# A change to a kernel

A Trainium2 kernel in raw Bass. Each change is traced through the code before it is run; then its result is given, and at the end why.

## The inputs

From the reference program:

~~~python
D_MODEL = 2048
BATCH = 1
SEQ = 512
DEPTH = 1
DEC_BATCH = 8
DEC_SEQ = 16
PAST_LEN = 128
CHUNK = 64
SSM_WIDTH = D_MODEL // 2
SSM_GROUP = 16
SSM_GROUPS = SSM_WIDTH // SSM_GROUP
SSM_STATE = 64
HEAD_DIM = 64
N_HEADS = (D_MODEL // 2) // HEAD_DIM
N_KV_HEADS = max(1, N_HEADS // 8)
GQA_GROUP = N_HEADS // N_KV_HEADS
ATTN_WIDTH = N_HEADS * HEAD_DIM
KV_WIDTH = N_KV_HEADS * HEAD_DIM
WINDOW = 128
BAND_CHUNKS = -(-WINDOW // CHUNK)
SCALE = HEAD_DIM ** -0.5
N_BUCKETS = 32
MAX_DISTANCE = 128
EPS = 1e-6
IN_WIDTH = 2 * SSM_WIDTH + 2 * ATTN_WIDTH + 2 * KV_WIDTH + 2 * D_MODEL
SPLITS = (SSM_WIDTH,
          2 * SSM_WIDTH,
          2 * SSM_WIDTH + ATTN_WIDTH,
          2 * SSM_WIDTH + ATTN_WIDTH + KV_WIDTH,
          2 * SSM_WIDTH + ATTN_WIDTH + 2 * KV_WIDTH,
          2 * SSM_WIDTH + 2 * ATTN_WIDTH + 2 * KV_WIDTH,
          2 * SSM_WIDTH + 2 * ATTN_WIDTH + 2 * KV_WIDTH + D_MODEL)
kernel_name = "hybrid_s5_swa_sink_stream_step"
~~~

The reference program's inputs, by name, type and shape:

~~~text
x_prompt: float32 [1, 512, 2048]
x_sample: float32 [8, 16, 2048]
cache_k: float32 [1, 8, 128, 2, 64]
cache_v: float32 [1, 8, 128, 2, 64]
state_ssm_re: float32 [1, 8, 64, 64]
state_ssm_im: float32 [1, 8, 64, 64]
norm_gain: float32 [1, 2048]
w_in: float32 [1, 2048, 8448]
ssm_a_re: float32 [1, 64, 64]
ssm_a_im: float32 [1, 64, 64]
ssm_log_dt: float32 [1, 64]
ssm_b_re: float32 [1, 64, 64, 16]
ssm_b_im: float32 [1, 64, 64, 16]
ssm_c_re: float32 [1, 64, 16, 64]
ssm_c_im: float32 [1, 64, 16, 64]
ssm_d: float32 [1, 1024]
w_glu: float32 [1, 1024, 1024]
b_glu: float32 [1, 1024]
q_gain: float32 [1, 64]
k_gain: float32 [1, 64]
attn_sinks: float32 [1, 16]
rel_bias: float32 [32, 16]
w_out_a: float32 [1, 1024, 2048]
w_out_b: float32 [1, 1024, 2048]
w_o: float32 [1, 2048, 2048]
~~~

## The kernel

This version passes the check below. Parts that the changes do not touch are left out, as marked.

~~~python
from contextlib import ExitStack
import concourse.bass as bass
from concourse import mybir
F32 = mybir.dt.float32
F32R = mybir.dt.float32r
ALU = mybir.AluOpType
ACT = mybir.ActivationFunctionType
AX = mybir.AxisListType
ds = bass.ds
P = 128
D = 2048
KT = D // P
PROMPT, SB, ST = 512, 8, 16
TOK = PROMPT + SB * ST
HALF = TOK // 2
TT = TOK // P
WB = 512
W = 1024
HT = W // P
GROUPS, CH, NS = 64, 16, 64
PAIRS = GROUPS // 2
STEP = 8
NCH = TOK // STEP
PCH = PROMPT // STEP
BLK = 8
HD, QC, BAND, PAD = 64, 64, 192, 128
SKEYS = PAD + ST
KVW = PAD + TOK
SCALE = HD ** -0.5
EPS = 1e-6
# ... lines 31 to 33 left out
U_K, U_V, U_Q, U_Z, U_G, U_GLU, U_OUT, U_WO = 8, 9, 10, 18, 34, 66, 70, 86
TWO_PI = 6.283185307179586
ROUND = 12582912.0
# ... lines 37 to 42 stand in the diff
        self.eng, self.sem, self.base, self.n = eng, sem, 0, 0
    def inc(self, ins):
        ins.then_inc(self.sem, 1)
        self.n += 1
    def wait(self):
        self.eng.wait_ge(self.sem, self.base + self.n)
    def loop(self, i, per):
        self.start = self.base + self.n
        self.base, self.n, self.per = self.start + i * per, 0, per
    def end(self, count):
        assert self.n == self.per, (self.n, self.per)
        self.base, self.n = self.start + self.per * count, 0
def build(nc, xT, gain, wts, cst, onehot, rel_tab, sinks, sinks_s, a_re, a_im, log_dt, b_re, b_im, c_re, c_im,
# ... lines 56 to 61 left out
    q_scr = dram("q_scr", (16, HD, TOK))
    k_scr = dram("k_scr", (2, HD, KVW))
    v_scr = dram("v_scr", (KVW, P))
# ... lines 65 to 72 left out
    def at(name, off, shape, dt=F32):
        return nc.alloc_sbuf_tensor_at(name, shape, dt, offset=SBUF0 + 4 * off)
    X, M, R, T, E, S = 0, 20480, 30720, 43008, 48128, 50688
# ... lines 76 to 92 left out
    powers = at("powers", M, [P, BLK, 2, 2, (STEP + 1) * CH])
    bT = at("bT", M + 4608, [P, BLK, 2, P])
    kk = at("kk", M + 6656, [P, 2, P])
# ... lines 96 to 120 left out
    raw = [at(f"raw{i}", R + 2048 * i, [P, D]) for i in range(2)]
    w_hi = [at(f"w_hi{i}", R + 4096 + 4096 * i, [P, D], F32R) for i in range(2)]
# ... lines 123 to 129 stand in the diff
    bim = at("bim", T + 3328, [P, PAIRS, CH])
    cre = at("cre", T + 3840, [P, PAIRS, CH])
# ... lines 132 to 143 left out
    Eb = [at(f"E{i}", E + 640 * i, [P, TOK]) for i in range(4)]
    Yb = [at(f"Y{t}", E + WB * t, [P, WB]) for t in range(TT)]
    rinv = at("rinv", S, [P, TOK])
# ... lines 147 to 153 stand in the diff
    def small(name, shape):
        nonlocal small_at
# ... lines 156 to 159 left out
    qgc = small("qgc", [P, 1])
    kgc = small("kgc", [P, 1])
# ... lines 162 to 174 left out
    tab = small("tab", [32, 16])
    diag = small("diag", [P, CH])
# ... lines 177 to 183 stand in the diff
        ps = ctx.enter_context(nc.psum_tensor("ps", [P, 8, 512], F32))
        x_loaded = [sem(f"x_loaded{k}") for k in range(KT)]
# ... lines 186 to 188 left out
        w_hi_done, w_split = sem("w_hi_done"), sem("w_split")
# ... lines 190 to 192 left out
        proj_done, half_done, acc_free = sem("proj_done"), sem("half_done"), sem("acc_free")
# ... lines 194 to 200 left out
        mats_ready = sem("mats_ready")
        kk_ready, kk_copied, kk_sum = sem("kk_ready"), sem("kk_copied"), sem("kk_sum")
# ... lines 203 to 211 stand in the diff
        v_ready, v_evac = sem("v_ready"), [sem(f"v_evac{p}") for p in range(2)]
# ... lines 213 to 239 left out
        def halves(t):
            return t.rearrange("p (h n) -> p h n", h=2)
        def tiles(*parts):
            return [t[:, k, :] for t in parts for k in range(t.shape[1])]
        x_tiles = tiles(x_hi), tiles(x_lo)
# ... lines 245 to 268 left out
        def _(spe):
            def load(n, slot):
                spe.dma_start(raw[slot][:], wts[ds(n, 1)].rearrange("a p n -> (a p) n")).then_inc(w_loaded[slot], 16)
# ... lines 272 to 276 left out
            for q in range(4):
                if q < 3:
                    spe.wait_ge(part_split, 2 * q + 1)
                else:
                    spe.wait_ge(w_split, 1)
                spe.dma_start(raw[0][:, quarter(q)], wts[2][:, quarter(q)]).then_inc(part_loaded[8 + q], 16)
            for t, src in ((tab, rel_tab), (hot, onehot)):
                spe.dma_start(t[:], src).then_inc(small_loaded, 16)
            spe.wait_ge(w_split, 2)
# ... lines 286 to 292 stand in the diff
                              log_dt[g2:g2 + 1, :].broadcast_to([64, PAIRS])).then_inc(ssm_loaded, 16)
                spe.dma_start(sk[64 * g2:64 * g2 + 64, :], sinks[g2:g2 + 1, :].broadcast_to([64, 8])).then_inc(ssm_loaded, 16)
            for h in range(8):
                spe.dma_start(skS[16 * h:16 * h + 16, :], sinks_s[h:h + 1, :].broadcast_to([16, 2])).then_inc(ssm_loaded, 16)
            def next_unit(n, p):
                spe.wait_ge(w_split, n - 1)
# ... lines 299 to 373 left out
        def _(pe):
            def k_tile(outs, p, k, k0, nk, act_tiles):
                c = (k0 + k) * P
                hi, lo = act_tiles
# ... lines 378 to 384 left out
            def product(outs, p, k0, nk, act_tiles, before=None):
                for k in range(nk):
                    if before is not None:
# ... lines 388 to 397 stand in the diff
                    last = nc.tensor.matmul(ps[:, bank + h, 0:HALF], weights[:], src[:, h * HALF:(h + 1) * HALF],
                                            start=True, stop=True)
                return last
            def parts_of_unit2(k):
                if k in (0, 4, 8):
                    pe.wait_ge(part_split, 6 + k // 4 + 1)
                if k == 12:
                    pe.wait_ge(w_split, 3)
            for k in range(KT):
                for p in range(2):
# ... lines 408 to 413 left out
                    if k == KT - 1:
                        last.then_inc(proj_done, 1)
# ... lines 416 to 418 left out
            nc.tensor.matmul(ps[0:16, 6, 0:RELW], tab[:], hot[:], start=True, stop=True).then_inc(rel_ready, 1)
# ... lines 420 to 494 stand in the diff
                    pe.wait_ge(v_evac[b % 2], b // 2)
                for j in range(4):
                    for g2 in range(2):
                        for ri in range(2):
                            col = (2 * (j % 2) + ri) * NCH
                            last = nc.tensor.matmul(ps[64 * g2:64 * g2 + 64, 4 + 2 * (b % 2) + j // 2, col:col + NCH],
# ... lines 501 to 510 stand in the diff
                for g in range(8):
                    out = ps[:, 6 + g % 2, (g // 2) * NCH:(g // 2 + 1) * NCH]
# ... lines 513 to 515 left out
            def scores(c, kv):
                pe.wait_ge(qk_loaded, 128 * c + 64 * kv + 64)
# ... lines 518 to 529 left out
            def weigh(bank):
                for keys, pt in ((Vm, PTm), (Vt, PTt)):
                    for par in range(2):
                        last = nc.tensor.matmul(
                            ps[64 * par:64 * par + 64, bank, 0:256].rearrange("p (j q) -> p j q", j=4), keys[:],
                            pt[:].rearrange("k (j a q) -> k j a q", j=4, a=2)[:, :, par, :],
                            start=keys is Vm, stop=keys is Vt)
# ... lines 537 to 552 stand in the diff
                weigh(4)
                turn()
                pe.wait_ge(smp_loaded, 80 * c + 80)
                for kv in range(2):
                    last = nc.tensor.matmul(ps[:, 5, kv * SKEYS:(kv + 1) * SKEYS],
# ... lines 558 to 564 stand in the diff
                for kv in range(2):
# ... lines 566 to 573 left out
                for kv in range(2):
                    for keys, pt in ((Vsm, PTsm), (Vst, PTst)):
                        for par in range(2):
                            last = nc.tensor.matmul(
# ... lines 578 to 580 left out
                                start=keys is Vsm, stop=keys is Vst)
# ... lines 582 to 592 stand in the diff
            glu_unit(U_GLU + 1, 1)
            glu_unit(U_GLU + 2, 0)
# ... lines 595 to 601 stand in the diff
                ready = (lambda k: pe.wait_ge(bra_split, k + 1)) if first else None
                product(acc4(p, 1), p, HT, HT, bra_tiles, ready).then_inc(proj_done, 1)
# ... lines 604 to 608 left out
            def wo_tile(p, k, t):
                hi, lo = mix_tiles[0][k][:, P * t:P * t + P], mix_tiles[1][k][:, P * t:P * t + P]
# ... lines 611 to 616 left out
            def wo_unit(b, kg):
                n = U_WO + 4 * b + kg
# ... lines 619 to 630 stand in the diff
                else:
                    rest = range(4 * kg, 4 * kg + 4)
                for k in rest:
                    if b == 0:
                        pe.wait_ge(mix_split, k + 1)
                    for t in range(TT):
                        if b and k == 0:
                            pe.wait_ge(y_free, TT * (b - 1) + t + 1)
# ... lines 639 to 646 left out
        def _(act):
            def A(out, in_, func, **kw):
                return nc.scalar.activation(out, in_, func, **kw)
            def load(out, src, s):
                act.dma_start(out, src).then_inc(s, 16)
            def hi(n, p, k):
                act.wait_ge(w_loaded[p], 16 * k + 16 * p - 16)
                act.wait_ge(proj_done, n - 1)
                A(w_hi[p][:], raw[p][:], ACT.Copy).then_inc(w_hi_done, 1)
# ... lines 656 to 685 left out
            act.wait_ge(x_split, KT)
            act.wait_ge(x_sq, KT)
            for p in range(2):
                act.wait_ge(proj_done, p + 1)
                A(halves(u_raw[p][:]), acc(p), ACT.Copy).then_inc(acc_free, 1)
            def root(var, count):
# ... lines 692 to 697 stand in the diff
            act.wait_ge(rel_ready, 1)
            A(fsb[:], ps[0:16, 6, 0:RELW], ACT.Copy).then_inc(rel_copied, 1)
            def store_u(n, p, i, split=True):
                if split:
                    hi(n + 2, p, i + 1)
                act.wait_ge(acc_free, n + 1)
                act.dma_start(u_scr[ds(n, 1)].rearrange("a p n -> (a p) n"), Eb[p][:]).then_inc(u_stored[p], 16)
            def kk_evac(i):
# ... lines 706 to 722 stand in the diff
                              kk[:]).then_inc(blk_stored, 16)
            for p in range(2):
                act.wait_ge(u_first, p + 1)
                act.dma_start(u_scr[p], Eb[p][:]).then_inc(u_stored[p], 16)
            hi(4, 0, 2)
            act.wait_ge(ssm_loaded, SSM * 16)
            A(sp["dt"][:], sp["dt"][:], ACT.Exp).then_inc(par_act, 1)
            act.wait_ge(par_dve, 1)
            A(sp["mag"][:], sp["arg"][:], ACT.Exp).then_inc(par_act, 1)
            act.wait_ge(par_dve, 2)
            A(sp["sn"][:], sp["rs"][:], ACT.Sin).then_inc(par_act, 1)
# ... lines 734 to 808 stand in the diff
                if b == 4:
                    gate_z(1, 0)
                act.wait_ge(v_ready, b + 1)
                if b % 2 == 0:
                    A(V_part(b), V_psum(b), ACT.Copy).then_inc(v_evac[0], 1)
# ... lines 814 to 987 left out
        def _(dve):
            v = nc.vector
            st = Steps(dve, dve_step)
            for k in range(KT):
# ... lines 992 to 996 left out
                if k:
                    if k > 1:
                        st.wait()
                    ins = v.tensor_tensor(ssum[:], ssum[:], sq[k % 2][:], ALU.add)
# ... lines 1001 to 1005 left out
            def tt(out, a, b, op):
                st.inc(v.tensor_tensor(out, a, b, op))
            def ts(out, a, c1, c2, o1, o2=None):
                st.inc(v.tensor_scalar(out, a, c1, c2, o1, o2) if o2 is not None else v.tensor_scalar(out, a, c1, None, o1))
            def inverse_root(var, count):
                dve.wait_ge(root_ready, count + 1)
                st.inc(v.reciprocal(sq[0][:], sq[0][:]))
                st.wait()
                dve.wait_ge(var_ready, count + 1)
                tt(sq[1][:], var[:], sq[0][:], ALU.mult)
                st.wait()
                tt(sq[1][:], sq[1][:], sq[0][:], ALU.mult)
                st.wait()
                ts(sq[1][:], sq[1][:], -0.5, 1.5, ALU.mult, ALU.add)
# ... lines 1020 to 1029 stand in the diff
                    return row(t).unsqueeze(2).to_broadcast([P, BLK, CH])
                def bc4(t):
# ... lines 1032 to 1048 left out
                for g2 in range(2):
                    r = slice(64 * g2, 64 * g2 + 64)
# ... lines 1051 to 1056 stand in the diff
                    nxt = power(k + 1)
                    tt(nxt[:, :, :, 0], pt1[:, :, :, 0], pt2[:, :, :, 1], ALU.add)
                    ins = v.tensor_tensor(nxt[:, :, :, 1], pt1[:, :, :, 1], pt2[:, :, :, 0], ALU.subtract)
# ... lines 1060 to 1062 left out
                    else:
                        ins.then_inc(mats_ready, 1)
            def skip_term(i):
                tt(dI[:], diag[:].unsqueeze(1).broadcast_to([P, 2, CH]), dsk[:, 2 * i:2 * i + 2].unsqueeze(2).to_broadcast([P, 2, CH]),
                   ALU.mult)
                dve.wait_ge(kk_copied, i + 1)
                st.wait()
                v.tensor_tensor(kk[:, :, 0:CH], kk[:, :, 0:CH], dI[:], ALU.add).then_inc(kk_sum, 1)
# ... lines 1071 to 1074 left out
            def evac_u(n, p, i):
                dve.wait_ge(proj_done, n + 1)
                dve.wait_ge(u_stored[p], 16 * i)
                scale_u(p, acc(p)).then_inc(acc_free, 1)
# ... lines 1079 to 1145 left out
            ts(nskS[:], skS[:], -1.0, None, ALU.mult)
# ... lines 1147 to 1206 stand in the diff
                tt(rc1[:], src, lr8[:], ALU.mult)
                tt(rc2[:], src, li8[:], ALU.mult)
                st.wait()
                tt(rc1[:], rc1[:], V[:, :, :, ds(c, 1)].rearrange("p j r o -> p j (r o)"), ALU.add)
                st.wait()
                tt(dst, rc1[:], rc2[:, :, ::-1], ALU.add)
# ... lines 1213 to 1221 stand in the diff
                dve.wait_ge(v_ready, b + 1)
                v.tensor_copy(V_part(b), V_psum(b)).then_inc(v_evac[1], 1)
# ... lines 1224 to 1346 left out
                tt(za, za, G_t[m].rearrange("p (s k) -> p s k", s=STEP), ALU.mult)
# ... lines 1348 to 1354 stand in the diff
                for t in BRB_AT[m]:
# ... lines 1356 to 1361 left out
            def mix(i, m, p):
                dve.wait_ge(proj_done, U_OUT + m + 1)
                dve.wait_ge(gate_loaded[p], 32 * i + 32)
# ... lines 1365 to 1371 stand in the diff
                dve.wait_ge(mix_hi_done, t + 1)
# ... lines 1373 to 1385 left out
            for b in range(4):
                for t in range(TT):
                    if t < TT - 1:
                        dve.wait_ge(y_tile, (TT - 1) * b + t + 1)
                    else:
                        dve.wait_ge(proj_done, U_WO + 4 * b + 4)
                    dve.wait_ge(res_loaded[t], 16 * b + 16)
                    v.tensor_tensor(Yb[t][:], ps[:, t, :], Yb[t][:], ALU.add).then_inc(y_free, 1)
def skew(flat, rows, width):
# ... lines 1395 to 1401 stand in the diff
    import concourse.bacc as bacc
# ... lines 1403 to 1409 left out
    w_in = units(a["w_in"][0], KT, 66)
# ... lines 1411 to 1417 stand in the diff
        return np.moveaxis(t, 0, 2).reshape((P, PAIRS) + t.shape[3:])
    cst = np.zeros((3, P, P), np.float32)
    cst[0] = np.eye(P)
    cst[1] = np.kron(np.eye(2), np.ones((HD, HD)))
    cst[2, :, 0:CH] = np.tile(np.eye(CH), (8, 1))
# ... lines 1423 to 1455 left out
    def kv(t):
        t = t.reshape(2, HD, 2 * P)
# ... lines 1458 to 1463 stand in the diff
~~~

## The check

Each version is built for the chip and then run in the instruction-level simulator with its race detector on. The run must end, and the outputs must be finite and agree with the reference within bounds. A version can fail by a data race, a semaphore race, a deadlock, NaN or inf, wrong values, a read of memory that it has not written, or a refusal by the build. The simulator fills memory that was never written with NaN and refuses most reads of bytes that still belong to an earlier tile.

## Change 1, to the kernel above

~~~diff
--- before.py
+++ after.py
@@ -37,6 +37,9 @@
 PI_IN = 3.1415925
 SBUF0 = 16512
 C_AT = (8, 11, 13, 16)
+NTOK = 10
+SSM_BANK = (6, 7, 5, 6)
+KV_BANK = (0, 1, 4, 2, 3)
 BRB_AT = ((), (), (0, 1), (2, 3), (4, 5), (6, 7), (), ())
 class Steps:
     def __init__(self, eng, sem):
@@ -123,7 +126,7 @@
     w_lo = [at(f"w_lo{i}", R + 6144 + 4096 * i, [P, D], F32R) for i in range(2)]
     sq = [at(f"sq{i}", T + 640 * i, [P, TOK]) for i in range(2)]
     ssum = at("ssum", T + 1280, [P, TOK])
-    k_norm = at("k_norm", T + 1280, [P, TOK])
+    k_norm = at("k_norm", T + 640, [P, TOK])
     sp = {n: at(f"sp_{n}", T + 1920 + 32 * i, [P, PAIRS]) for i, n in enumerate(
         "are aim dt arg mag ang t k ks r rc rs sn cs den lr li nr cr ci x1 x2 p2r p2i p4r p4i y1 y2".split())}
     bre = at("bre", T + 2816, [P, PAIRS, CH])
@@ -147,7 +150,6 @@
     Qp = at("Qp", S + 640, [P, 4, QC])
     Hst = at("Hst", S + 1152, [P, 8, NCH])
     ident = at("ident", S + 1792, [P, P])
-    bones = at("bones", S + 1920, [P, P])
     lr8 = at("lr8", S + 2048, [P, PAIRS, 2])
     li8 = at("li8", S + 2112, [P, PAIRS, 2])
     small_at = S + 2176
@@ -177,7 +179,11 @@
     zeros = at("zeros", E + 2056, [P, P])
     fsb = at("fsb", E + 2184, [16, RELW])
     ones = at("ones", E, [P, P])
-    vN = at("vN", E + 1920, [P, 5, P])
+    kvb = at("kvb", E + 1280, [P, TT, 2 * P])
+    q_tok = [at(f"q_tok{i}", (E, T + 2560)[i], [P, TT, WB]) for i in range(2)]
+    sq_tok = [at(f"sq_tok{i}", (T + 1280, M + 9344)[i], [P, WB]) for i in range(2)]
+    hvar, hroot, htmp = [at(n, T + 1792 + 40 * i, [P, 8 * TT]) for i, n in enumerate(("hvar", "hroot", "htmp"))]
+    rt = at("rt", T + 1912, [P, TT])
     with ctx:
         def sem(name):
             return ctx.enter_context(nc.semaphore(name))
@@ -203,9 +209,12 @@
         bt_ready, bt_copied = sem("bt_ready"), sem("bt_copied")
         blk_stored, c_stored = sem("blk_stored"), sem("c_stored")
         u_stored = [sem(f"u_stored{p}") for p in range(2)]
-        sq_done, norm_ready, normed = sem("sq_done"), sem("norm_ready"), sem("normed")
         var_ready, root_ready = sem("var_ready"), sem("root_ready")
-        v_trans, v_copied = sem("v_trans"), sem("v_copied")
+        tok_ready, tok_var, tok_root, tok_scale = sem("tok_ready"), sem("tok_var"), sem("tok_root"), sem("tok_scale")
+        tok_tile, tok_free = sem("tok_tile"), sem("tok_free")
+        sq_done, sq_read, hvar_ready, hroot_ready = sem("sq_done"), sem("sq_read"), sem("hvar_ready"), sem("hroot_ready")
+        k_normed, k_turned, k_copied = sem("k_normed"), sem("k_turned"), sem("k_copied")
+        q_normed, q_turned, q_copied = sem("q_normed"), sem("q_turned"), sem("q_copied")
         k_stored, v_stored, q_stored = sem("k_stored"), sem("v_stored"), [sem(f"q_stored{p}") for p in range(2)]
         pads_stored = sem("pads_stored")
         u_loaded, bst_loaded = sem("u_loaded"), [sem(f"bst_loaded{p}") for p in range(2)]
@@ -286,7 +295,7 @@
             load(3, 1)
             for t, src in ((sp["are"], a_re), (sp["aim"], a_im), (bre, b_re), (bim, b_im), (cre, c_re),
                            (cim, c_im), (dsk, dskip), (bcol, bglu), (qgc, qg), (kgc, kg),
-                           (ident, cst[0]), (bones, cst[1]), (diag, cst[2][:, 0:CH])):
+                           (ident, cst[0]), (diag, cst[2][:, 0:CH])):
                 spe.dma_start(t[:], src).then_inc(ssm_loaded, 16)
             for g2 in range(2):
                 spe.dma_start(sp["dt"][64 * g2:64 * g2 + 64, :],
@@ -388,10 +397,12 @@
                         before(k)
                     last = k_tile(outs, p, k, k0, nk, act_tiles)
                 return last
-            def in_unit(n, p, before=None, whole=True):
+            def in_unit(n, p, before=None, whole=True, free=None):
                 if whole:
                     pe.wait_ge(w_split, n + 1)
-                pe.wait_ge(acc_free, n - 1)
+                if free is None:
+                    free = n - 1
+                pe.wait_ge(acc_free, free)
                 product(acc(p), p, 0, KT, x_tiles, before).then_inc(proj_done, 1)
             def sum_squares(src, bank, weights):
                 for h in range(2):
@@ -420,75 +431,131 @@
             pe.wait_ge(ssum_done, 1)
             pe.wait_ge(prep, 2)
             sum_squares(ssum, 4, ones).then_inc(ss_ready, 1)
+            for t in range(TT):
+                last = nc.tensor.matmul(ps[:, 7, t:t + 1], ssum[:, P * t:P * t + P], ones[:, 0:1], start=True, stop=True)
+            last.then_inc(tok_ready, 1)
             def ssm_mats(i):
                 pe.wait_ge(mats_ready, i + 1)
                 for jj in range(2):
                     for ri in range(2):
                         for q in range(4):
                             j = 4 * jj + q
-                            last = nc.tensor.matmul(ps[32 * q:32 * q + 32, 4, jj * P:(jj + 1) * P],
+                            last = nc.tensor.matmul(ps[32 * q:32 * q + 32, 5, jj * P:(jj + 1) * P],
                                                     bdiag[:, j, ri, :], powers[:, j, 0, ri, 0:P],
                                                     start=(ri == 0), stop=(ri == 1))
                 last.then_inc(kk_ready, 1)
-                for half in range(2):
-                    if half:
+                for part in range(4):
+                    if part == 2:
                         pe.wait_ge(kk_copied, i + 1)
-                    for j in range(4):
+                    if part == 3:
+                        pe.wait_ge(bt_copied, 4 * i + 1)
+                    for j in range(2):
                         for ri in range(2):
-                            s = 2 * j + ri
-                            last = nc.tensor.transpose(ps[:, (6, 4)[half] + s // 4, (s % 4) * P:(s % 4 + 1) * P],
-                                                       powers[:, 4 * half + j, 1, ri, 0:P], ident[:])
+                            last = nc.tensor.transpose(ps[:, SSM_BANK[part], (2 * j + ri) * P:(2 * j + ri + 1) * P],
+                                                       powers[:, 2 * part + j, 1, ri, 0:P], ident[:])
                     last.then_inc(bt_ready, 1)
             in_unit(2, 0, parts_of_unit2, False)
             in_unit(3, 1)
             in_unit(4, 0)
             in_unit(5, 1)
+            in_unit(6, 0)
             pe.wait_ge(ssm_loaded, SSM * 16)
             pe.wait_ge(rel_copied, 1)
             pe.wait_ge(var_ready, 1)
+            pe.wait_ge(tok_var, 1)
             ssm_mats(0)
-            in_unit(6, 0)
             in_unit(7, 1)
-            pe.wait_ge(bt_copied, 2)
-            ssm_mats(1)
-            in_unit(U_K, 0)
-            in_unit(U_V, 1)
-            pe.wait_ge(bt_copied, 4)
-            ssm_mats(2)
-            def k_and_v(k):
+            def tok_product(out, p, k, t, c, width):
+                hi, lo = x_tiles[0][k][:, P * t:P * t + P], x_tiles[1][k][:, P * t:P * t + P]
+                for act, w in ((hi, w_hi), (hi, w_lo), (lo, w_hi)):
+                    last = nc.tensor.matmul(out, act, w[p][:, c:c + width],
+                                            start=(k == 0 and act is hi and w is w_hi),
+                                            stop=(k == KT - 1 and act is lo))
+                return last
+            def kv_tile(k, t):
+                return tok_product(ps[:, KV_BANK[t], 0:2 * P], k // 8, k, t, k % 8 * 2 * P, 2 * P)
+            pe.wait_ge(acc_free, 7)
+            for g in range(2):
+                pe.wait_ge(w_split, U_K + g + 1)
+                if g == 0:
+                    for k in range(6):
+                        for t in range(3):
+                            kv_tile(k, t)
+                    pe.wait_ge(acc_free, 8)
+                    for k in range(6):
+                        for t in range(3, TT):
+                            kv_tile(k, t)
+                for k in range(8 * g if g else 6, 8 * g + 8):
+                    if k == 13:
+                        pe.wait_ge(bt_copied, 4)
+                        ssm_mats(1)
+                    for t in range(TT):
+                        last = kv_tile(k, t)
+                        if k == KT - 1 and t < TT - 1:
+                            last.then_inc(tok_tile, 1)
+                last.then_inc(proj_done, 1)
+            def turn_k():
+                pe.wait_ge(bt_copied, 8)
+                pe.wait_ge(k_normed, 1)
+                for t in range(TT):
+                    last = nc.tensor.transpose(ps[:, 5 + t // 4, (t % 4) * P:(t % 4 + 1) * P], kvb[:, t, 0:P], ident[:])
+                last.then_inc(k_turned, 1)
+            def turn_q(b, first):
+                pe.wait_ge(q_normed, TT * b + TT)
+                pe.wait_ge(q_copied, 4 * b + first)
+                for t in range(TT):
+                    for r in range(2):
+                        out = ps[:, 5 + r, P * t:P * t + P] if t < 4 else ps[:, 7, P * r:P * r + P]
+                        last = nc.tensor.transpose(out, q_tok[b][:, t, P * (first + r):P * (first + r) + P], ident[:])
+                last.then_inc(q_turned, 1)
+            def q_before(b, k):
+                if b == 0:
+                    if k == 5:
+                        turn_k()
+                    if k == 9:
+                        pe.wait_ge(k_copied, 1)
+                        ssm_mats(2)
+                else:
+                    if k == 5:
+                        pe.wait_ge(bt_copied, 12)
+                        ssm_mats(3)
+                    if k == 10:
+                        pe.wait_ge(bt_copied, 16)
+                        turn_q(0, 0)
+                    if k == 13:
+                        turn_q(0, 2)
+            for b in range(2):
+                for k in range(KT):
+                    n, p = U_Q + 4 * b + k // 4, k // 4 % 2
+                    if k % 4 == 0:
+                        pe.wait_ge(w_split, n + 1)
+                    q_before(b, k)
+                    for i in range(TT):
+                        t = KV_BANK[i] if b == 0 and k == 0 else i
+                        if k == 0:
+                            pe.wait_ge(tok_free, TT * b + i + 1)
+                        last = tok_product(ps[:, t, :], p, k, t, (k % 4) * WB, WB)
+                        if k == KT - 1 and t < TT - 1:
+                            last.then_inc(tok_tile, 1)
+                    if k % 4 == 3:
+                        last.then_inc(proj_done, 1)
+            def last_turns(k):
                 if k == 2:
-                    pe.wait_ge(bt_copied, 6)
-                    pe.wait_ge(sq_done, 1)
-                    sum_squares(Eb[2], 4, bones).then_inc(norm_ready, 1)
-                    pe.wait_ge(acc_free, U_V + 1)
-                    for j in range(5):
-                        last = nc.tensor.transpose(ps[:, 6 + j // 4, (j % 4) * P:(j % 4 + 1) * P],
-                                                   Eb[1][:, j * P:(j + 1) * P], ident[:])
-                    last.then_inc(v_trans, 1)
-            def squares_of(j):
-                def before(k):
-                    if k == 4:
-                        pe.wait_ge(bt_copied, 8)
-                        for p in range(2):
-                            pe.wait_ge(sq_done, j + p + 2)
-                            pe.wait_ge(var_ready, j + p + 1)
-                            sum_squares(Eb[2 + p], 4 + 2 * p, bones).then_inc(norm_ready, 1)
-                return before
-            in_unit(U_Q, 0, k_and_v)
-            in_unit(U_Q + 1, 1)
-            pe.wait_ge(var_ready, 2)
-            pe.wait_ge(v_copied, 2)
-            ssm_mats(3)
-            with pe.Fori(1, 4) as i:
-                in_unit(U_Q + 2 * i, 0, squares_of(2 * i - 2))
-                in_unit(U_Q + 2 * i + 1, 1)
-            in_unit(U_Z, 0, squares_of(6))
-            in_unit(U_Z + 1, 1)
+                    turn_q(1, 0)
+                if k == 6:
+                    turn_q(1, 2)
+            pe.wait_ge(tok_free, 2 * TT + 2)
+            in_unit(U_Z, 0, free=8)
+            pe.wait_ge(tok_free, 2 * TT + 4)
+            in_unit(U_Z + 1, 1, last_turns, free=8)
+            def z_unit(n, p):
+                in_unit(n, p, free=n - 1 - NTOK)
             pe.wait_ge(u_loaded, 16 * 8)
-            pe.wait_ge(normed, 9)
+            pe.wait_ge(q_copied, 8)
+            pe.wait_ge(tok_free, 3 * TT)
             for b in range(8):
                 if b == 4:
-                    in_unit(U_Z + 2, 0)
+                    z_unit(U_Z + 2, 0)
                 if b % 2 == 0:
                     pe.wait_ge(bst_loaded[b // 2 % 2], 16 * (b // 4 + 1))
                 if b >= 2:
@@ -501,10 +568,10 @@
                                                     Bst[b // 2 % 2][:, 4 * (b % 2) + j, ri, 64 * g2:64 * g2 + 64],
                                                     U[:, 2 * (4 * b + j) + g2, :], start=True, stop=True)
                 last.then_inc(v_ready, 1)
-            in_unit(U_Z + 3, 1)
+            z_unit(U_Z + 3, 1)
             with pe.Fori(2, 8) as i:
                 for p in range(2):
-                    in_unit(U_Z + 2 * i + p, p)
+                    z_unit(U_Z + 2 * i + p, p)
             def y_unit(c):
                 pe.wait_ge(y_loaded, 272 * c + 272)
                 pe.wait_ge(h_staged, 64 * c + 64)
@@ -537,16 +604,16 @@
                 last.then_inc(pv_done, 1)
             with pe.Fori(0, 8) as c:
                 n = U_G + 4 * c
-                in_unit(n, 0)
+                z_unit(n, 0)
                 y_unit(c)
                 pe.wait_ge(o_copied, 3 * c + 1)
                 scores(c, 0)
-                in_unit(n + 1, 1)
+                z_unit(n + 1, 1)
                 pe.wait_ge(gelu_done, c + 1)
                 pe.wait_ge(probs, 3 * c + 1)
                 turn()
                 scores(c, 1)
-                in_unit(n + 2, 0)
+                z_unit(n + 2, 0)
                 pe.wait_ge(pt_copied, 3 * c + 1)
                 pe.wait_ge(probs, 3 * c + 2)
                 pe.wait_ge(vb_loaded, 64 * c + 32)
@@ -558,7 +625,7 @@
                                             Qs[:, 8 * kv:8 * kv + 8, :].rearrange("p a q -> p (a q)"),
                                             Ks[:, kv, :], start=True, stop=True)
                 last.then_inc(scored, 1)
-                in_unit(n + 3, 1)
+                z_unit(n + 3, 1)
                 pe.wait_ge(pt_copied, 3 * c + 2)
                 pe.wait_ge(probs, 3 * c + 3)
                 smp = Sb[:].rearrange("p j s -> p (j s)")
@@ -582,11 +649,11 @@
                 last.then_inc(pv_done, 1)
             def glu_unit(n, p, first=False):
                 pe.wait_ge(w_split, n + 1)
-                pe.wait_ge(acc_free, n - 1)
+                pe.wait_ge(acc_free, n - 1 - NTOK)
                 ready = (lambda k: pe.wait_ge(g_split, k + 1)) if first else None
                 product(acc4(p, 0), p, 0, HT, g_tiles, ready).then_inc(half_done, 1)
                 if first:
-                    pe.wait_ge(acc_free, n)
+                    pe.wait_ge(acc_free, n - NTOK)
                 product(acc4(p, 1), p, HT, HT, g_tiles).then_inc(proj_done, 1)
             glu_unit(U_GLU, 0, True)
             pe.wait_ge(o_copied, 25)
@@ -595,7 +662,7 @@
             glu_unit(U_GLU + 3, 1)
             def out_unit(n, p, first=False):
                 pe.wait_ge(w_split, n + 1)
-                pe.wait_ge(acc_free, n - 1)
+                pe.wait_ge(acc_free, n - 1 - NTOK)
                 if first:
                     pe.wait_ge(brb_split, HT)
                 product(acc4(p, 0), p, 0, HT, brb_tiles)
@@ -619,12 +686,12 @@
                 p = kg % 2
                 pe.wait_ge(w_split, n + 1)
                 if b == 0 and kg == 0:
-                    pe.wait_ge(acc_free, U_WO - 1)
+                    pe.wait_ge(acc_free, U_WO - 1 - NTOK)
                     for k in range(2):
                         pe.wait_ge(mix_split, k + 1)
                         for t in range(4):
                             wo_tile(p, k, t)
-                    pe.wait_ge(acc_free, U_WO)
+                    pe.wait_ge(acc_free, U_WO - NTOK)
                     for k in range(2):
                         last = wo_tile(p, k, 4)
                     rest = range(2, 4)
@@ -692,6 +759,8 @@
                 act.wait_ge(var_ready, count + 1)
                 A(sq[0][:], var[:], ACT.Sqrt).then_inc(root_ready, 1)
             root(rinv, 0)
+            act.wait_ge(tok_var, 1)
+            A(rt[:], hvar[:, 0:TT], ACT.Sqrt).then_inc(tok_root, 1)
             act.wait_ge(w_loaded[1], 16)
             act.wait_ge(proj_done, 2)
             A(w_hi[1][:], raw[1][:], ACT.Copy).then_inc(w_hi_done, 1)
@@ -706,17 +775,16 @@
                 if i:
                     act.wait_ge(blk_stored, 32 * i)
                 act.wait_ge(kk_ready, i + 1)
-                A(kk[:], ps[:, 4, 0:2 * P].rearrange("p (j n) -> p j n", j=2), ACT.Copy).then_inc(kk_copied, 1)
+                A(kk[:], ps[:, 5, 0:2 * P].rearrange("p (j n) -> p j n", j=2), ACT.Copy).then_inc(kk_copied, 1)
             def bt_evac(i):
-                for half in range(2):
-                    act.wait_ge(bt_ready, 2 * i + half + 1)
-                    b0 = (6, 4)[half]
-                    dst = bT[:, 4 * half:4 * half + 4].rearrange("p (b j) r n -> p b j r n", b=2)
-                    src = ps[:, b0:b0 + 2, :].rearrange("p b (j r n) -> p b j r n", j=2, r=2)
-                    A(dst[:, :, :, 0], src[:, :, :, 0], ACT.Copy)
-                    A(dst[:, :, :, 1], src[:, :, :, 1], ACT.Copy, scale=-1.0).then_inc(bt_copied, 1)
+                for part in range(4):
+                    act.wait_ge(bt_ready, 4 * i + part + 1)
+                    dst = bT[:, 2 * part:2 * part + 2]
+                    src = ps[:, SSM_BANK[part], :].rearrange("p (j r n) -> p j r n", j=2, r=2)
+                    A(dst[:, :, 0], src[:, :, 0], ACT.Copy)
+                    A(dst[:, :, 1], src[:, :, 1], ACT.Copy, scale=-1.0).then_inc(bt_copied, 1)
             def ssm_store(i):
-                act.wait_ge(bt_copied, 2 * i + 2)
+                act.wait_ge(bt_copied, 4 * i + 4)
                 act.dma_start(b_scr[:, ds(BLK * i, BLK)], bT[:]).then_inc(blk_stored, 16)
                 act.wait_ge(kk_sum, i + 1)
                 act.dma_start(m_scr.rearrange("g c n -> (g c) n").rearrange("(m q) n -> q m n", q=P)[:, 2 * i:2 * i + 2],
@@ -734,75 +802,103 @@
             A(sp["cs"][:], sp["rc"][:], ACT.Sin).then_inc(par_act, 1)
             store_u(2, 0, 1, False)
             store_u(3, 1, 1)
-            for i in range(2, 4):
-                store_u(2 * i, 0, i)
-                store_u(2 * i + 1, 1, i)
-                kk_evac(i - 2)
-                bt_evac(i - 2)
-                ssm_store(i - 2)
-            def square(n, p, i):
-                hi(n + 2, p, i + 1)
-                act.wait_ge(acc_free, n + 1)
-                A(Eb[2 + p][:], Eb[p][:], ACT.Square).then_inc(sq_done, 1)
+            store_u(4, 0, 2)
+            store_u(5, 1, 2)
+            kk_evac(0)
+            bt_evac(0)
+            store_u(6, 0, 3)
+            ssm_store(0)
+            store_u(7, 1, 3)
+            hi(U_Q, 0, U_Q // 2)
+            kk_evac(1)
+            bt_evac(1)
+            ssm_store(1)
+            def tok_evac(blk, n, dst, src):
+                for t in range(TT):
+                    if t < TT - 1:
+                        act.wait_ge(tok_tile, (TT - 1) * blk + t + 1)
+                    else:
+                        act.wait_ge(proj_done, n + 1)
+                    A(dst[:, t, :], src(t), ACT.Copy, scale=rt[:, t:t + 1]).then_inc(tok_free, 1)
             act.wait_ge(pads_stored, 16 * 3)
             act.wait_ge(f_stored, 16)
-            def store_q(i, p):
-                act.wait_ge(normed, 2 * i + p + 2)
-                act.dma_start(q_scr[ds(4 * i + 2 * p, 2)].rearrange("a d n -> (a d) n"), Eb[p][:]).then_inc(q_stored[p], 16)
-            square(U_K, 0, U_K // 2)
-            kk_evac(2)
-            bt_evac(2)
-            hi(U_V + 2, 1, U_V // 2 + 1)
-            ssm_store(2)
-            act.wait_ge(v_trans, 1)
-            A(vN[:].rearrange("p j n -> p (j n)")[:, 0:512], ps[:, 6, :], ACT.Copy).then_inc(v_copied, 1)
-            A(vN[:, 4, :], ps[:, 7, 0:P], ACT.Copy).then_inc(v_copied, 1)
-            act.wait_ge(v_copied, 2)
-            load(v_scr[PAD:KVW, :].rearrange("(j p) n -> p j n", p=P), vN[:], v_stored)
-            load(v_out, Eb[1][:, PROMPT - P:TOK], v_stored)
+            act.wait_ge(tok_scale, 1)
+            tok_evac(0, U_V, kvb, lambda t: ps[:, KV_BANK[t], 0:2 * P])
+            hi(U_Q + 1, 1, U_Q // 2)
+            act.wait_ge(tok_free, TT)
+            A(sq[0][:].rearrange("p (t n) -> p t n", t=TT), kvb[:, :, 0:P], ACT.Square).then_inc(sq_done, 1)
+            load(v_scr[PAD:KVW, :].rearrange("(j p) n -> p j n", p=P), kvb[:, :, P:2 * P], v_stored)
+            load(v_out.rearrange("p (j n) -> p j n", j=2), kvb[:, 3:5, P:2 * P], v_stored)
+            def head_root(i, count):
+                act.wait_ge(hvar_ready, i + 1)
+                A(hroot[:, 0:count], hvar[:, 0:count], ACT.Sqrt).then_inc(hroot_ready, 1)
+            head_root(0, 2 * TT)
             hi(U_Q + 2, 0, U_Q // 2 + 1)
-            root(Eb[2], 1)
-            kk_evac(3)
-            act.wait_ge(normed, 1)
+            act.wait_ge(k_turned, 1)
+            A(k_norm[:], ps[:, 5:7, :].rearrange("p b n -> p (b n)")[:, 0:TOK], ACT.Copy,
+              scale=kgc[:, 0:1]).then_inc(k_copied, 1)
+            act.wait_ge(k_copied, 1)
             for kv in range(2):
                 load(k_scr[kv, 0:HD, PAD:KVW], k_norm[64 * kv:64 * kv + 64, :], k_stored)
             load(k_out, k_norm[:, PROMPT - P:TOK], k_stored)
+            hi(U_Q + 3, 1, U_Q // 2 + 1)
+            kk_evac(2)
+            bt_evac(2)
+            ssm_store(2)
+            hi(U_Q + 4, 0, U_Q // 2 + 2)
+            def q_squares(b):
+                act.wait_ge(tok_free, TT * b + 2 * TT)
+                for t in range(TT):
+                    m = TT * b + t
+                    if m > 1:
+                        act.wait_ge(sq_read, m - 1)
+                    A(sq_tok[m % 2][:], q_tok[b][:, t, :], ACT.Square).then_inc(sq_done, 1)
+            def store_q(b, first):
+                act.wait_ge(q_turned, 2 * b + first // 2 + 1)
+                for r in range(2):
+                    j = 4 * b + first + r
+                    if j >= 2:
+                        act.wait_ge(q_stored[r], 16 * (j // 2))
+                    A(sq[r][:, 0:4 * P], ps[:, 5 + r, :], ACT.Copy, scale=qgc[:, 0:1])
+                    A(sq[r][:, 4 * P:TOK], ps[:, 7, P * r:P * r + P], ACT.Copy, scale=qgc[:, 0:1]).then_inc(q_copied, 1)
+                    act.wait_ge(q_copied, j + 1)
+                    act.dma_start(q_scr[2 * j:2 * j + 2].rearrange("a d n -> (a d) n"), sq[r][:]).then_inc(q_stored[r], 16)
+            for p in range(2):
+                act.wait_ge(u_stored[p], 64)
+            act.wait_ge(v_stored, 32)
+            act.wait_ge(k_stored, 48)
+            tok_evac(1, U_Q + 3, q_tok[0], lambda t: ps[:, t, :])
+            hi(U_Q + 5, 1, U_Q // 2 + 2)
+            q_squares(0)
+            kk_evac(3)
             bt_evac(3)
-            act.wait_ge(v_stored, 32)
-            def square_q(i, p):
-                act.wait_ge(acc_free, U_Q + 2 * i + p + 1)
-                A(Eb[2 + p][:], Eb[p][:], ACT.Square).then_inc(sq_done, 1)
-            for p in range(2):
-                square_q(0, p)
-            hi(U_Q + 3, 1, U_Q // 2 + 1)
+            head_root(1, 8 * TT)
             ssm_store(3)
-            def finish_q(i):
-                root(Eb[2], 2 * i + 2)
-                store_q(i, 0)
-                root(Eb[3], 2 * i + 3)
-                hi(U_Q + 2 * i + 4, 0, U_Q // 2 + i + 2)
-                store_q(i, 1)
-            def squares_q(i):
-                square_q(i, 0)
-                hi(U_Q + 2 * i + 3, 1, U_Q // 2 + i + 1)
-                square_q(i, 1)
-            finish_q(0)
-            squares_q(1)
-            with act.Fori(2, 4) as i:
-                finish_q(i - 1)
-                squares_q(i)
-            finish_q(3)
+            hi(U_Q + 6, 0, U_Q // 2 + 3)
+            hi(U_Q + 7, 1, U_Q // 2 + 3)
+            store_q(0, 0)
+            store_q(0, 2)
+            hi(U_Z, 0, U_Z // 2)
+            act.wait_ge(mats_ready, 4)
+            tok_evac(2, U_Q + 7, q_tok[1], lambda t: ps[:, t, :])
+            hi(U_Z + 1, 1, U_Z // 2)
+            q_squares(1)
+            head_root(2, 8 * TT)
+            hi(U_Z + 2, 0, U_Z // 2 + 1)
+            store_q(1, 0)
+            store_q(1, 2)
             def gate(func, scr, n, idx, p, i, split=True):
                 if split:
                     hi(n + 2, p, i + 1)
-                act.wait_ge(acc_free, n + 1)
+                act.wait_ge(acc_free, n + 1 - NTOK)
                 A(Eb[p][:], Eb[p][:], func).then_inc(gated, 1)
                 act.wait_ge(gated, idx + 1)
                 act.dma_start(scr, Eb[p][:]).then_inc(z_stored[p], 16)
             def gate_z(i, p, split=True):
                 gate(ACT.Silu, z_scr[ds(2 * i + p, 1)].rearrange("a p n -> (a p) n"), U_Z + 2 * i + p, 2 * i + p, p,
                      U_Z // 2 + i, split)
-            act.wait_ge(k_stored, 48)
+            for p in range(2):
+                act.wait_ge(q_stored[p], 64)
             gate_z(0, 0, False)
             gate_z(0, 1)
             for b in range(8):
@@ -1020,10 +1116,21 @@
                 st.wait()
             dve.wait_ge(ss_ready, 1)
             v.tensor_scalar(halves(rinv[:]), ps[:, 4:6, 0:HALF], 1.0 / D, EPS, ALU.mult, ALU.add).then_inc(var_ready, 1)
+            dve.wait_ge(tok_ready, 1)
+            v.tensor_scalar(hvar[:, 0:TT], ps[:, 7, 0:TT], 1.0 / D, EPS, ALU.mult, ALU.add).then_inc(tok_var, 1)
             inverse_root(rinv, 0)
             tt(rinv[:], sq[0][:], sq[1][:], ALU.mult)
             st.wait()
-            def mats(i):
+            def small_root(var, root, tmp):
+                st.inc(v.reciprocal(root, root))
+                st.wait()
+                tt(tmp, var, root, ALU.mult)
+                st.wait()
+                tt(tmp, tmp, root, ALU.mult)
+                st.wait()
+                ts(tmp, tmp, -0.5, 1.5, ALU.mult, ALU.add)
+                st.wait()
+            def mats(i, at={}):
                 def row(t):
                     return t[:, ds(BLK * i, BLK)]
                 def bc(t):
@@ -1051,6 +1158,8 @@
                     for ri in range(2):
                         ts(bdiag[r, :, ri, CH * g2:CH * g2 + CH], p0[r, :, 1, ri], (1.0, -1.0)[ri], None, ALU.mult)
                 for k in range(STEP):
+                    if k in at:
+                        at[k]()
                     tt(flat4(pt1[:]), flat4(power(k)), bc4(s["lr"]), ALU.mult)
                     tt(flat4(pt2[:]), flat4(power(k)), bc4(s["li"]), ALU.mult)
                     st.wait()
@@ -1147,60 +1256,69 @@
             st.inc(v.memset(bdiag[:], 0.0))
             st.wait()
             def block_free(i):
-                dve.wait_ge(bt_ready, 2 * i)
+                dve.wait_ge(bt_ready, 4 * i)
                 dve.wait_ge(c_stored, 64 * i)
+            def tok_rinv():
+                dve.wait_ge(tok_var, 1)
+                dve.wait_ge(tok_root, 1)
+                small_root(hvar[:, 0:TT], rt[:], htmp[:, 0:TT])
+                v.tensor_tensor(rt[:], rt[:], htmp[:, 0:TT], ALU.mult).then_inc(tok_scale, 1)
+            def head_var(count):
+                v.tensor_scalar(hvar[:, 0:count], hvar[:, 0:count], 1.0 / HD, EPS, ALU.mult, ALU.add).then_inc(hvar_ready, 1)
+            def head_norm(i, count):
+                dve.wait_ge(hvar_ready, i + 1)
+                dve.wait_ge(hroot_ready, i + 1)
+                small_root(hvar[:, 0:count], hroot[:, 0:count], htmp[:, 0:count])
+                tt(hroot[:, 0:count], hroot[:, 0:count], htmp[:, 0:count], ALU.mult)
+                st.wait()
+            def k_squares():
+                dve.wait_ge(tok_scale, 1)
+                dve.wait_ge(sq_done, 1)
+                st.inc(v.tensor_reduce(hvar[:, 0:2 * TT], sq[0][:].rearrange("p (h d) -> p h d", d=HD), AX.X, ALU.add))
+                st.wait()
+                head_var(2 * TT)
+            def k_scale():
+                head_norm(0, 2 * TT)
+                k4 = kvb[:, :, 0:P].rearrange("p t (h d) -> p t h d", h=2)
+                r4 = hroot[:, 0:2 * TT].rearrange("p (t h) -> p t h", h=2).unsqueeze(3).broadcast_to([P, TT, 2, HD])
+                v.tensor_tensor(k4, k4, r4, ALU.mult).then_inc(k_normed, 1)
+            def q_norms(b):
+                for t in range(TT):
+                    m = TT * b + t
+                    dve.wait_ge(sq_done, m + 2)
+                    v.tensor_reduce(hvar[:, 8 * t:8 * t + 8], sq_tok[m % 2][:].rearrange("p (h d) -> p h d", d=HD),
+                                    AX.X, ALU.add).then_inc(sq_read, 1)
+                dve.wait_ge(sq_read, TT * b + TT)
+                head_var(8 * TT)
+                head_norm(b + 1, 8 * TT)
+                for t in range(TT):
+                    q3 = q_tok[b][:, t, :].rearrange("p (h d) -> p h d", d=HD)
+                    v.tensor_tensor(q3, q3, hroot[:, 8 * t:8 * t + 8].unsqueeze(2).to_broadcast([P, 8, HD]),
+                                    ALU.mult).then_inc(q_normed, 1)
             evac_u(3, 1, 1)
-            for i in range(2, 4):
-                if i > 2:
-                    block_free(i - 2)
-                mats(i - 2)
-                for p in range(2):
-                    evac_u(2 * i + p, p, i)
-                skip_term(i - 2)
+            mats(0, {4: lambda: evac_u(4, 0, 2)})
+            evac_u(5, 1, 2)
+            tok_rinv()
+            evac_u(6, 0, 3)
+            skip_term(0)
+            block_free(1)
+            mats(1, {4: lambda: evac_u(7, 1, 3)})
+            skip_term(1)
             block_free(2)
-            mats(2)
+            mats(2, {3: k_squares, 6: k_scale})
+            skip_term(2)
+            block_free(3)
+            mats(3)
+            q_norms(0)
+            skip_term(3)
+            q_norms(1)
             def evac(n, p, wait=None):
                 dve.wait_ge(proj_done, n + 1)
                 if wait is not None:
                     wait()
                 v.tensor_tensor(halves(Eb[p][:]), acc(p), halves(rinv[:]), ALU.mult).then_inc(acc_free, 1)
-            def norm_var(count, p):
-                dve.wait_ge(norm_ready, count + 1)
-                v.tensor_scalar(halves(Eb[2 + p][:]), ps[:, 4 + 2 * p:6 + 2 * p, 0:HALF], 1.0 / HD, EPS,
-                                ALU.mult, ALU.add).then_inc(var_ready, 1)
-            def norm(count, p, gcolumn, out):
-                inverse_root(Eb[2 + p], count + 1)
-                tt(sq[0][:], sq[0][:], sq[1][:], ALU.mult)
-                st.wait()
-                v.scalar_tensor_tensor(out=out[:], in0=Eb[p][:], scalar=gcolumn[:, 0:1], in1=sq[0][:],
-                                       op0=ALU.mult, op1=ALU.mult).then_inc(normed, 1)
-            evac(U_K, 0, lambda: dve.wait_ge(u_stored[0], 64))
-            evac(U_V, 1, lambda: dve.wait_ge(u_stored[1], 64))
-            skip_term(2)
-            block_free(3)
-            mats(3)
-            norm_var(0, 0)
-            norm(0, 0, kgc, k_norm)
-            for p in range(2):
-                def free():
-                    dve.wait_ge(normed, 1)
-                    dve.wait_ge(v_stored, 32)
-                evac(U_Q + p, p, free)
-            skip_term(3)
-            for p in range(2):
-                norm_var(p + 1, p)
-                norm(p + 1, p, qgc, Eb[p])
-            with dve.Fori(1, 4) as i:
-                st.loop(i - 1, 10)
-                for p in range(2):
-                    evac(U_Q + 2 * i + p, p, lambda: dve.wait_ge(q_stored[p], 16 * i))
-                for p in range(2):
-                    norm_var(2 * i + p + 1, p)
-                    norm(2 * i + p + 1, p, qgc, Eb[p])
-            st.end(3)
             def z_evac(i, p):
                 def wait():
-                    dve.wait_ge(q_stored[p], 64)
                     dve.wait_ge(z_stored[p], 16 * i)
                 evac(U_Z + 2 * i + p, p, wait)
             def chunk_step(c, src, dst):
@@ -1213,9 +1331,11 @@
                 st.wait()
             def hcol(c):
                 return H[:, :, :, ds(c, 1)].rearrange("p j r o -> p j (r o)")
+            dve.wait_ge(q_turned, 2)
             for p in range(2):
                 z_evac(0, p)
-            dve.wait_ge(k_stored, 48)
+            for p in range(2):
+                dve.wait_ge(q_stored[p], 64)
             for b in range(1, 8, 2):
                 if b == 5:
                     z_evac(1, 0)
@@ -1348,7 +1468,7 @@
             st.wait()
             for m in range(HT):
                 if m % 2:
-                    dve.wait_ge(acc_free, U_GLU + m // 2 + 1)
+                    dve.wait_ge(acc_free, U_GLU + m // 2 + 1 - NTOK)
                 else:
                     dve.wait_ge(glu_sig, m // 2 + 1)
                 v.tensor_tensor(Eb[m % 2][:], Eb[m % 2][:], za_in[:, m, :], ALU.mult).then_inc(bra_done, 1)
@@ -1365,7 +1485,7 @@
                 tt(halves(Eb[2 + p][:]), acc4(p, 0), halves(Eb[2 + p][:]), ALU.mult)
                 v.tensor_tensor(halves(Eb[p][:]), acc4(p, 1), halves(Eb[p][:]), ALU.mult).then_inc(acc_free, 1)
                 st.wait()
-                dve.wait_ge(acc_free, U_OUT + m + 1)
+                dve.wait_ge(acc_free, U_OUT + m + 1 - NTOK)
                 v.tensor_tensor(mixed[:, ds(m, 1), :].rearrange("p a n -> p (a n)"), Eb[p][:], Eb[2 + p][:],
                                 ALU.add).then_inc(mix_done, 1)
             def mix_lo_tile(t):
@@ -1395,7 +1515,7 @@
     span = RELW - 1
     return flat[:, QC - 1:QC - 1 + rows * span].rearrange("h (q w) -> q h w", w=span)[:, :, 0:width]
 SMALL = 2
-SSM = 13 + 4 + 8
+SSM = 12 + 4 + 8
 def kernel(**inputs):
     import math
     import numpy as np
@@ -1411,7 +1531,9 @@
     glu = cols(a["w_glu"][0], HT, HT).reshape(4, 2, P, HT, P).transpose(0, 2, 1, 3, 4).reshape(4, P, D)
     ab = np.stack([cols(a["w_out_b"][0], HT, KT), cols(a["w_out_a"][0], HT, KT)], 2).reshape(KT, P, D)
     w_o = a["w_o"][0].reshape(4, 4, P, 4, WB).transpose(3, 0, 2, 1, 4).reshape(KT, P, D)
-    wts = np.concatenate([w_in[0:8], w_in[24:26], w_in[16:24], w_in[8:16], w_in[26:34], w_in[34:66],
+    w_kv = a["w_in"][0][:, 3072:3328].reshape(2, 8, P, 2 * P).transpose(0, 2, 1, 3).reshape(2, P, D)
+    w_q = a["w_in"][0][:, 2048:3072].reshape(4, 4, P, 2, WB).transpose(3, 0, 2, 1, 4).reshape(8, P, D)
+    wts = np.concatenate([w_in[0:8], w_kv, w_q, w_in[8:16], w_in[26:34], w_in[34:66],
                           glu, ab, w_o], 0)
     def by_state(t):
         t = t.reshape((PAIRS, 2, NS) + t.shape[2:])
@@ -1458,6 +1580,7 @@
         return (t[:, :, :P].transpose(2, 0, 1).reshape(1, 1, P, 2, HD),
                 t[:, :, P:].reshape(2, HD, SB, ST).transpose(2, 3, 0, 1).reshape(1, SB, ST, 2, HD))
     kp, ks = kv(r["out_k_out"])
-    vp, vs = kv(r["out_v_out"])
+    v_tok = r["out_v_out"].reshape(P, 2, 2, HD).transpose(1, 0, 2, 3)
+    vp, vs = v_tok[0].reshape(1, 1, P, 2, HD), v_tok[1].reshape(1, SB, ST, 2, HD)
     res = (y[:PROMPT].reshape(1, PROMPT, D), y[PROMPT:].reshape(SB, ST, D), hp[0], hp[1], kp, vp, hs[0], hs[1], ks, vs)
     return tuple(np.ascontiguousarray(t) for t in res)
~~~

### Trace

1. Hunks, in order.
- Constants NTOK=10, SSM_BANK, KV_BANK.
- k_norm moves to T+640 (sq[1]); bones goes.
- New tiles: kvb (E+1280), q_tok (E, T+2560), sq_tok (T+1280, M+9344), hvar/hroot/htmp/rt (T+1792 to T+1917).
- Semaphores: sq_done, norm_ready, normed, v_trans, v_copied become the tok_*, k_*, q_*, hvar/hroot set.
- SP loads one tile fewer; SSM 13 to 12.
- PE: in_unit gets `free`; five N=1 matmuls into bank 7; kk to bank 5; bT in four parts; K/V and Q are computed token-major; transposes follow; later acc_free counts drop by 10.
- ACT: tok_evac, squares, roots, store_q.
- DVE: small_root, head norms, evac_u moved inside mats.
- Host: w_kv, w_q, and the v_out layout.

2. Counts. The load list is are, aim, bre, bim, cre, cim, dsk, bcol, qgc, kgc, ident, diag = 12; with 4 and 8 more it is 24, which matches `12 + 4 + 8`. acc_free: units 0 to 7 give 8, units 8 to 17 none, so unit 18 gives 9. gate_z(0,0) waits 18+1-10 = 9. z_unit(20) waits 9, which is unit 18 drained. These agree.

3. Token variance. hvar and rt lie inside ssum (T+1280 to T+1920). Can DVE overwrite ssum while PE reads it? DVE waits `tok_ready`, attached to the last N=1 matmul, and the Trainium skill's TensorE page says matmuls complete in program order. ones sits in Eb[0], and the scaled u write comes later on DVE than that wait. Five start=True groups share bank 7 in disjoint columns and none accumulates later, so cleared bits do no harm.

4. ssm_mats banks. kk goes in bank 5, whose sum was read before var_ready 1. Part 0 uses bank 6 (rel_copied), part 1 bank 7 (tok_var 1), part 2 bank 5 after `kk_copied, i + 1`, part 3 bank 6 after `bt_copied, 4 * i + 1`. For i=1 to 3 the callers first wait bt_copied 4, 8, 12. Each part holds 2x2x128 = 512 columns, one bank. block_free's 4*i matches four bt_ready per block.

5. Early schedule. Unit 6 needs acc_free 5, from evac_u(4) inside mats(0) at k=4; that needs proj_done 5 and u_stored[0] 32, given by store_u(2). ACT runs kk_evac(0) after store_u(5), and PE reaches ssm_mats(0) after unit 6. store_u(6) needs acc_free 7, from evac_u(6), which precedes skip_term(0); ssm_store(0) follows. evac_u(7) needs proj_done 8 and u_stored[1] 48. No cycle.

6. K/V product. Banks 0, 1, 4 start after acc_free 7, banks 2, 3 after 8. Each of the five groups has its own bank, starts only at k=0 on (hi, w_hi), and stops at k=15 on lo. Columns: `k % 8 * 2 * P` is (k%8)*256, and w_kv reshapes to (2,8,P,256) then (2,P,8*256). tok_tile gives 4 and the fifth tile gives proj_done 10; tok_evac(0) waits 1 to 4, then U_V+1 = 10. At k=13 PE needs mats_ready 2 and ACT's kk_evac(1), which sits after hi(10), needing only proj_done 9.

7. kvb covers zeros and fsb; ACT waits pads_stored 48 and f_stored 16 first. Square writes sq[0] with head order t*2+kv, and k_squares reduces 640/64 = 10 groups of 64. k_scale runs at k=6 of mats(2): hroot_ready 1 comes from head_root(0), which ACT runs before hi(12). The 4-D operand has three free dims (5, 2, 64), and the V DMAs read other columns.

8. turn_k at k=5 waits bt_copied 8 and k_normed 1, writing bank 5 and bank 6 columns 0 to 127. k_norm reads 640 contiguous columns of banks 5 and 6. Its place, sq[1], was last used for rinv. k=9 waits k_copied before ssm_mats(2); ACT reaches kk_evac(2) after hi(13), needing proj_done 12, given at k=7.

9. Q blocks. For b=0, k=0 the bank order 0,1,4,2,3 waits tok_free 1 to 5, the same order as tok_evac(0). The name t is both bank and token tile, so sums stay in place. For b=1 the waits are 6 to 10. w_q has axes (kg, kk, p, b, n) turned to (b, kg, p, kk, n), matching unit U_Q+4b+k//4 and column (k%4)*512.

10. q_tok[0] fills all of E. Do older readers remain? ACT waits u_stored 64 on both, v_stored 32, k_stored 48, and k_turned earlier. q_tok[1] covers late sp entries, bre, bim, cre: `mats_ready, 4` precedes, and ssm_store(3) already waited kk_sum 4, which closes skip_term(3).

11. Squares. m=2 waits sq_read 1, m=9 waits 8: the slot's previous reader is done. DVE waits sq_done m+2 since K used one. ACT's order is q_squares(0), kk_evac(3), bt_evac(3), head_root(1), ssm_store(3); DVE does mats(3), q_norms(0), skip_term(3). kk_sum 4 needs hroot_ready 2, which precedes it. sq_tok[1] at M+9344: the tiles above kk in M and the later loads there are left out, so overlap cannot be settled.

12. turn_q. (0,0) at k=10 waits bt_copied 16; (0,2) waits q_copied 2; (1,0) 4; (1,2) 6. store_q j runs 0 to 7; j=2 and 3 wait q_stored 16, j=6 and 7 wait 48, one DMA in flight per semaphore. Heads are 2j, and four stores give 64. hi(17) precedes store_q(0,0), so PE can enter k=12.

13. Entry to Z. U_Z takes banks 0, 1 after tok_free 12, U_Z+1 banks 2, 3 after 14. The b loop uses banks 4 to 7 after q_copied 8 and tok_free 15. The removed normed and k_stored waits: DVE waits q_turned 2 before overwriting Eb over q_tok[0], then q_stored 64; ACT also waits q_stored 64, which implies q_turned 4, so q_tok[1] has been read.

14. Host v_out: kvb[:, 3:5] holds tokens 384 to 639, read back as (p, j, kv, d) and transposed to j first. Correct shape and order.

15. No fault is found in the printed lines. The riskiest access is the Eb overwrite over q_tok[0], closed by `dve.wait_ge(q_turned, 2)`. Residual risk lies in M+9344 and in left-out waits. A pass is forecast.

Verdict before the run: it passes the check (chance of passing: 80 in 100).

### Result

The version passed the check. It also gave the right result on a Trainium2 chip.

## Why change 1 passed

A near version failed with a data race:

~~~text
PsumBankConflict: PSUM bank conflict (core 0): Activation READ(ps) and the earlier PE WRITE(ps) both use PSUM bank 6, partitions 0-31, and nothing orders them: the earlier instruction is PE instruction #1547 and engine Activation is only synchronized with PE instructions through #1544.
Prior Instruction I-2225 :  PE Matmult out=[dt.float32@ps_set+3456:[[4096, 128], [1, 128]]] in=[dt.float32@ident_166_set:[[128, 128], [1, 128]], dt.float32@q_tok0_192_set+1152:[[2560, 128], [1, 128]]] start_tensor_calc=True stop_tensor_calc=True is_transpose=True tile_size=(128, 128) tile_position=(0, 0) 
[cut]
~~~

From that version to this one:

~~~diff
--- before.py
+++ after.py
@@ -504,10 +504,9 @@
                 pe.wait_ge(q_normed, TT * b + TT)
                 pe.wait_ge(q_copied, 4 * b + first)
-                for r in range(2):
-                    for t in range(TT):
-                        i = TT * r + t
-                        last = nc.tensor.transpose(ps[:, 5 + i // 4, (i % 4) * P:(i % 4 + 1) * P],
-                                                   q_tok[b][:, t, P * (first + r):P * (first + r) + P], ident[:])
-                    last.then_inc(q_turned, 1)
+                for t in range(TT):
+                    for r in range(2):
+                        out = ps[:, 5 + r, P * t:P * t + P] if t < 4 else ps[:, 7, P * r:P * r + P]
+                        last = nc.tensor.transpose(out, q_tok[b][:, t, P * (first + r):P * (first + r) + P], ident[:])
+                last.then_inc(q_turned, 1)
             def q_before(b, k):
                 if b == 0:
@@ -856,11 +855,11 @@
                     A(sq_tok[m % 2][:], q_tok[b][:, t, :], ACT.Square).then_inc(sq_done, 1)
             def store_q(b, first):
+                act.wait_ge(q_turned, 2 * b + first // 2 + 1)
                 for r in range(2):
                     j = 4 * b + first + r
-                    act.wait_ge(q_turned, j + 1)
                     if j >= 2:
                         act.wait_ge(q_stored[r], 16 * (j // 2))
-                    A(sq[r][:], ps[:, 5:8, :].rearrange("p b n -> p (b n)")[:, TOK * r:TOK * r + TOK], ACT.Copy,
-                      scale=qgc[:, 0:1]).then_inc(q_copied, 1)
+                    A(sq[r][:, 0:4 * P], ps[:, 5 + r, :], ACT.Copy, scale=qgc[:, 0:1])
+                    A(sq[r][:, 4 * P:TOK], ps[:, 7, P * r:P * r + P], ACT.Copy, scale=qgc[:, 0:1]).then_inc(q_copied, 1)
                     act.wait_ge(q_copied, j + 1)
                     act.dma_start(q_scr[2 * j:2 * j + 2].rearrange("a d n -> (a d) n"), sq[r][:]).then_inc(q_stored[r], 16)
@@ -1333,5 +1332,5 @@
             def hcol(c):
                 return H[:, :, :, ds(c, 1)].rearrange("p j r o -> p j (r o)")
-            dve.wait_ge(q_turned, 4)
+            dve.wait_ge(q_turned, 2)
             for p in range(2):
                 z_evac(0, p)
~~~

The easiest place to break is the PSUM hand-over of the turned Q tiles. `turn_q` transposes two head pairs, five 128-column tiles each, into banks 5 to 7. The near version packed them as `i = TT * r + t` and raised `q_turned` after each `r`. So r=0 filled bank 5 and the first quarter of bank 6, and r=1 went on in bank 6.

ACT, released by `act.wait_ge(q_turned, j + 1)`, could read bank 6 while PE still wrote it. The message names that pair. Offset 3456 is 384 words into bank 6 (start 3072), so i=7: r=1, t=2, agreeing with `q_tok0` offset 1152 = 2*512+128. The ordering reached #1544, which fits i=4, the last tile of r=0; #1547 is three later.

This version writes four tiles of each r to its own bank `5 + r` and both fifth tiles to bank 7, and raises `q_turned` once, after all ten. ACT waits that count before either copy, and `pe.wait_ge(q_copied, 4 * b + first)` holds the next turn until both pairs have been copied.

The rule is in the message and on the Trainium skill's PSUM page: two engines on one bank and quadrant collide, even at disjoint columns. The near version was not run on a chip.

The trace in hindsight. The forecast was right. Step 12 came closest: it checked the `q_copied` and `q_stored` counts of `turn_q`. It never said which banks the two head pairs use, nor why one `q_turned` covers both, so the risk shown by the near version was passed over. Step 15 named the Eb overwrite instead.

Step 6, "needing only proj_done 9", is false: `hi` also waits `w_loaded[p]`, here 16*5 - 16 = 64. The conclusion stands.

Step 11 left the overlap at M+9344 open because of omitted lines; the pass settles it for the simulator's check, and the one correct chip run agrees.

To carry over. When transposes for two consumers are packed across PSUM banks, list the banks per consumer: if a bank holds tiles of both in one quadrant, the semaphore that releases the reader must follow the last write to that bank, or PE must wait for that read before it writes the bank again, even at disjoint columns.
